# A change to a kernel

A Trainium2 kernel in raw Bass. Each change is traced through the code before it is run; then its result is given, and at the end why.

## The inputs

From the reference program:

~~~python
D_MODEL = 1024
BATCH = 1
SEQ = 1024
DEPTH = 1
DEC_BATCH = 8
DEC_SEQ = 1
PAST_LEN = 256
PAGE_SIZE = 128
SSM_INNER = 2 * D_MODEL
SSM_HEAD_DIM = 64
SSM_HEADS = SSM_INNER // SSM_HEAD_DIM
SSM_GROUPS = 4
SSM_STATE = 128
SSM_CONV = 4
SSM_CHUNK = 128
SSM_GN = SSM_GROUPS * SSM_STATE
SSM_CONV_DIM = SSM_INNER + 2 * SSM_GN
ATTN_HEAD_DIM = 64
ATTN_HEADS = D_MODEL // ATTN_HEAD_DIM
ATTN_KV_HEADS = 4
ATTN_WIDTH = ATTN_HEADS * ATTN_HEAD_DIM
IDX_HEADS = 4
IDX_DIM = 64
IDX_WEIGHT_SCALE = IDX_HEADS ** -0.5 * IDX_DIM ** -0.5
TOPK_MAX = 256
Q_BLOCK = 128
ROPE_THETA = 10000.0
FFN_HIDDEN = ((8 * D_MODEL + 3 * 256 - 1) // (3 * 256)) * 256
NORM_EPS = 1e-6
IN_SPLITS = (SSM_INNER, SSM_INNER, SSM_GN, SSM_GN, SSM_HEADS,
             ATTN_WIDTH, ATTN_KV_HEADS * ATTN_HEAD_DIM, ATTN_KV_HEADS * ATTN_HEAD_DIM,
             IDX_HEADS * IDX_DIM, IDX_DIM, IDX_HEADS, D_MODEL, D_MODEL)
IN_DIM = sum(IN_SPLITS)
kernel_name = 'ssd_dsa_gated_hybrid_step'
~~~

The reference program's inputs, by name, type and shape:

~~~text
x_prompt: float32 [1, 1024, 1024]
x_sample: float32 [8, 1, 1024]
cache_k: float32 [1, 20, 128, 4, 64]
cache_v: float32 [1, 20, 128, 4, 64]
cache_kidx: float32 [1, 20, 128, 64]
state_conv: float32 [1, 8, 3, 3072]
state_ssm: float32 [1, 8, 32, 64, 128]
page_table: int32 [8, 2]
c_prompt: float32 [1, 1024]
c_sample: float32 [8, 1024]
w_ada: float32 [1, 1024, 6144]
b_ada: float32 [1, 6144]
norm1_g: float32 [1, 1024]
w_in: float32 [1, 1024, 9060]
conv_w: float32 [1, 4, 3072]
conv_b: float32 [1, 3072]
dt_bias: float32 [1, 32]
a_log: float32 [1, 32]
d_skip: float32 [1, 32]
ssm_norm_g: float32 [1, 2048]
w_proj_ssm: float32 [1, 2048, 1024]
w_proj_attn: float32 [1, 1024, 1024]
w_out: float32 [1, 1024, 1024]
norm2_g: float32 [1, 1024]
w_ffn_in: float32 [1, 1024, 5632]
w_ffn_out: float32 [1, 2816, 1024]
final_g: float32 [1024]
~~~

## The kernel

This version passes the check below. Parts that the changes do not touch are left out, as marked.

~~~python
from contextlib import ExitStack
import concourse.bass as bass
from concourse import mybir
F32 = mybir.dt.float32
F32R = mybir.dt.float32r
I32 = mybir.dt.int32
BF16 = mybir.dt.bfloat16
ALU = mybir.AluOpType
ACT = mybir.ActivationFunctionType
AX = mybir.AxisListType
P = 128
D = 1024
SEQ, DEC = 1024, 8
NT = SEQ + DEC
TT = SEQ // P
KB = D // P
TC, CW = 3, NT // 3
EPS = 1e-6
INNER, HEADS, HD, GROUPS, NST, CONV = 2048, 32, 64, 4, 128, 4
# ... lines 20 to 22 left out
AH, KVH = 16, 4
# ... lines 24 to 27 left out
TOPK = min(256, SEQ // 4)
STOPK = min(256, SKEYS // 4)
FFN = 2816
FB = FFN // P
# ... lines 32 to 34 left out
ATT_SCALE = HD ** -0.5
# ... lines 36 to 40 left out
def rows_of(t):
    return P if t < TT else DEC
class Chip:
    pass
def weight_slabs(A):
# ... lines 46 to 54 left out
    for i in range(ADA_FIRST):
        add("ada", (k8(0), cols(A["w_ada"], 256 * i, 256)))
# ... lines 57 to 65 left out
            add("gates", (k8(0), cols(A["w_ada"], 256 * (ADA_FIRST + 2 * i + j), 256)))
    for g in range(GROUPS):
        n = f"g{g}" if g else "gates"
        for i in range(2):
            add(n, (k8(0), cols(A["w_in"], C_X + GW * g + 256 * i, 256)))
        add(n, (k8(0, P), cols(A["w_in"], C_B + P * g, P)), (k8(P, P), cols(A["w_in"], C_C + P * g, P)))
        n = f"g{g}"
        for i in range(2):
            add(n, (k8(0), cols(A["w_in"], C_Z + GW * g + 256 * i, 256)))
    return slabs, span
def ring_landed(K, n):
    return K.landed[n % RING], 16 * sum(len(K.slabs[m]) for m in range(n % RING, n + 1, RING))
def ring_load(K, eng, stage, used):
    first, last = K.span[stage]
    for n in range(first + RING, min(last + RING, len(K.slabs))):
        eng.wait_ge(*used(n - RING - first))
        for place, src in K.slabs[n]:
# ... lines 83 to 91 stand in the diff
        c_rows = sb("c_rows", [9, D])
        c_silu = sb("c_silu", [9, D])
# ... lines 94 to 106 stand in the diff
            sp.dma_start(c_rows[1:9, :], A["c_sample"]).then_inc(c_in, 16)
            sp.dma_start(K.ident[:], A["k_ident"]).then_inc(K.ident_in, 16)
            for n in range(RING):
# ... lines 110 to 198 stand in the diff
                r = rows_of(t)
# ... lines 200 to 260 stand in the diff
    n_slabs = last - first
    SMALL, QI, KK, V, Q0 = 0, 1, 2, 3, 4
    with ExitStack() as ctx:
        def sb(name, shape):
            return ctx.enter_context(nc.sbuf_tensor(name, shape, F32))
        stg = sb("stg", [P, 2, 9, 256])
        rot = sb("rot", [P, 2, 9, 256])
        tmp = sb("tmp", [P, 2, 256])
        gemm, out_of_ps = K.sem("qkv_in_psum"), K.sem("qkv_rows")
        t_a, t_b, rotated = K.sem("rope_cos_part"), K.sem("rope_sin_part"), K.sem("roped_tiles")
        dtT_ps, kept = K.sem("dtT_in_psum"), K.sem("sample_rows_kept")
        turned, moved = K.sem("qk_turned"), K.sem("qk_moved")
        ki_stored, k_stored, v_stored = (K.store_sem(n) for n in ("ki_stored", "k_stored", "v_stored"))
        block = ctx.enter_context(nc.Block())
        rope_cols = [(32, 1), (0, 4), (0, 4), None] + [(0, 4)] * 4
        roped_before = [9 * sum(1 for c in rope_cols[:s] if c) for s in range(n_slabs + 1)]
        def turns(s):
# ... lines 278 to 287 left out
            return [(lambda t, j=j: r[:, t, P * j:P * j + P], P,
                     [(full, T.qiT[:, j, :] if s == QI else T.qT[:, 2 * (s - Q0) + j, 0:SEQ])]) for j in range(2)]
        units = [(s, src, w, dst, h) for s in range(n_slabs) for src, w, dst in turns(s) for h in range(2)]
        units_before = [sum(1 for u in units if u[0] < s) for s in range(n_slabs + 1)]
        @block.sync
        def _(sp):
            for dst, name in ((K.cos, "k_cos"), (K.sin, "k_sin")):
                sp.dma_start(dst[:], A[name]).then_inc(K.const_in, 16)
            ring_load(K, sp, "qkv", lambda i: (gemm, 9 * i + 9) if i else (dtT_ps, 1))
        @block.gpsimd
        def _(pool):
            pool.wait_ge(rotated, roped_before[SMALL + 1])
            r = rot[:, SMALL % 2]
            pool.dma_start(A["kidx_prompt"][0, 0].rearrange("(t p) d -> p t d", p=P), r[:, 0:TT, 32:96]).then_inc(ki_stored, 16)
            pool.dma_start(A["kidx_sample"][0, :, 0], r[0:DEC, TT, 32:96]).then_inc(ki_stored, 16)
            pool.wait_ge(rotated, roped_before[KK + 1])
            r = rot[:, KK % 2]
            pool.dma_start(A["k_prompt"][0, 0].rearrange("(t p) g d -> p t (g d)", p=P), r[:, 0:TT, :]).then_inc(k_stored, 16)
            pool.dma_start(A["k_sample"][0, :, 0].rearrange("b g d -> b (g d)"), r[0:DEC, TT, :]).then_inc(k_stored, 16)
            pool.wait_ge(out_of_ps, 9 * (V + 1))
            pool.dma_start(A["v_prompt"][0, 0].rearrange("(t p) g d -> p t (g d)", p=P), T.v[:, 0:TT, :]).then_inc(v_stored, 16)
            pool.dma_start(A["v_sample"][0, :, 0].rearrange("b g d -> b (g d)"), T.v[0:DEC, TT, :]).then_inc(v_stored, 16)
            for done in (ki_stored, k_stored, v_stored):
                pool.wait_ge(done, 32)
        @block.scalar
        def _(act):
            def rows(s):
                for t in range(9):
                    r, n = rows_of(t), 100 if s == SMALL else 256
# ... lines 317 to 319 left out
                    dst = T.v[0:r, t, :] if s == V else stg[0:r, s % 2, t, 0:n]
                    nc.scalar.copy(dst, ps[0:r, (9 * s + t) % 4, 0:n]).then_inc(out_of_ps, 1)
            def turn_moves(s):
                for u in range(units_before[s], units_before[s + 1]):
                    _, _, _, places, h = units[u]
                    act.wait_ge(turned, u + 1)
                    for rows, dst in places:
                        mv = nc.scalar.copy(dst[:, 512 * h:512 * h + 512], ps[rows, 4 + u % 3, :])
                    mv.then_inc(moved, 1)
# ... lines 329 to 334 left out
        def _(dve):
            m = 0
            dve.wait_ge(K.const_in, 16 * 12)
            for s in range(n_slabs):
# ... lines 339 to 346 left out
                if s >= 2:
                    dve.wait_ge(turned, units_before[s - 1])
# ... lines 349 to 381 left out
        def _(pe):
            def gemm_slab(s):
# ... lines 384 to 386 left out
                pe.wait_ge(*ring_landed(K, n))
# ... lines 388 to 395 left out
            def turn_slab(s):
                for u in range(units_before[s], units_before[s + 1]):
                    _, src, w, _, h = units[u]
                    if u >= 3:
                        pe.wait_ge(moved, u - 2)
# ... lines 401 to 404 left out
                    mm.then_inc(turned, 1)
# ... lines 406 to 415 left out
BIAS_AT = [P * i * (i + 1) // 2 for i in range(TT + 1)]
def select(K, hT, T):
    nc, A, ps = K.nc, K.A, K.ps
    first, last = K.span["gates"]
    with ExitStack() as ctx:
        def sb(name, shape):
            return ctx.enter_context(nc.sbuf_tensor(name, shape, F32))
# ... lines 423 to 432 left out
        step = K.sem("select_step")
        score_step, score_done, picked = K.sem("score_step"), K.sem("score_done"), K.sem("keys_picked")
        mod_sum, mod_kept, mod_out = K.sem("mod_sums"), K.sem("mod_kept"), [K.store_sem(f"mod_stored{i}") for i in range(2)]
        block = ctx.enter_context(nc.Block())
# ... lines 437 to 453 left out
        def _(sp):
            def used(i):
                if i >= 24:
                    return xbc_sum, 2 * TC * (i - 23)
                return (mod_sum, 2 * (i // 3) + i % 3) if i % 3 else (gemm, 2 * TC * (i // 3 + 1))
            ring_load(K, sp, "gates", used)
        @block.gpsimd
        def _(pool):
# ... lines 462 to 466 left out
            for i in range(2, TT):
                L = P * (i + 1)
                sc = score[:, i % 2, 0:L]
# ... lines 470 to 479 left out
                v.tensor_tensor(sc[:, L - P:L], sc[:, L - P:L], K.diag_off[:], ALU.add).then_inc(score_done, 1)
        @block.tensor
        def _(pe):
            for kind, u in order:
# ... lines 484 to 494 left out
                else:
# ... lines 496 to 498 left out
                    if kind == "mod":
                        n = first + 3 * (u // 2) + 1 + u % 2
                        pe.wait_ge(*ring_landed(K, n))
# ... lines 502 to 506 left out
                    if kind == "xbc":
                        f, c = u // TC, u % TC
                        if u % (2 * TC) == 0:
                            pe.wait_ge(*ring_landed(K, first + 24 + f // 2))
# ... lines 511 to 525 left out
        def _(act):
            for kind, u in order:
                if kind == "index":
                    i, h = units[u]
                    L = P * (i + 1)
# ... lines 531 to 566 left out
        def _(dve):
# ... lines 568 to 576 left out
            for i in range(2, TT):
                L = P * (i + 1)
                sc, wk, e, cu = score[:, i % 2, 0:L], work[:, 0:L], eq[:, 0:L], cum[:, 0:L]
# ... lines 580 to 596 left out
def attend(K, T):
    nc, A, ps = K.nc, K.A, K.ps
    with ExitStack() as ctx:
        def sb(name, shape):
            return ctx.enter_context(nc.sbuf_tensor(name, shape, F32))
# ... lines 602 to 609 left out
        total, inv = sb("total", [P, 2, AH]), sb("inv", [P, 2, AH])
# ... lines 611 to 616 left out
        block = ctx.enter_context(nc.Block())
# ... lines 618 to 620 left out
        def chunks(i):
            L = P * (i + 1)
# ... lines 623 to 627 left out
        def _(sp):
            sp.dma_start(own_head[:], A["k_head"][0:AH, 0:D]).then_inc(head_in, 16)
# ... lines 630 to 662 left out
                events.append(("inv", tile(n) - 1, n))
# ... lines 664 to 666 left out
        for e, (kind, q, _) in enumerate(events):
# ... lines 668 to 673 left out
        def _(pe):
# ... lines 675 to 688 left out
            def turn(n):
                i = tile(n)
                pe.wait_ge(probs, n + 1)
                for q in range(turn_groups(n), turn_groups(n) + (1 if i < 4 else 2)):
                    e = seen["prob", q]
                    bank_free(pe, e)
                    b0 = 4 * (q - turn_groups(n))
                    for b in range(b0, min(b0 + 4, i + 1)):
                        mm = nc.tensor.transpose(ps[:, 4 + e % 3, P * (b - b0):P * (b - b0) + P],
                                                 prob[:, n % 2, P * b:P * b + P], K.ident[:])
                    mm.then_inc(t_ps, 1)
# ... lines 700 to 742 left out
        def _(dve):
            def logit(n):
                i = tile(n)
                L = P * (i + 1)
# ... lines 747 to 749 left out
                nc.vector.tensor_tensor_reduce(
                    out=prob[:, n % 2, 0:L], in0=ps[:, 2 * (n % 2):2 * (n % 2) + 2, :].rearrange("p a n -> p (a n)")[:, chunks(i)[0]:chunks(i)[0] + L],
                    in1=T.bias[:, BIAS_AT[i]:BIAS_AT[i] + L], scale=1.0, scalar=FAR, op0=ALU.add, op1=ALU.max,
                    accum_out=top[:, n % 2:n % 2 + 1]).then_inc(logits, 1)
# ... lines 754 to 767 left out
            def scale(i):
# ... lines 769 to 788 left out
        def _(act):
            e = 0
            def move(upto):
# ... lines 792 to 808 left out
            def exp(n):
                i, h = tile(n), n % AH
                L = P * (i + 1)
# ... lines 812 to 814 left out
                nc.scalar.activation(prob[:, n % 2, 0:L], prob[:, n % 2, 0:L], ACT.Exp, bias=nbias[:, n % 2:n % 2 + 1],
                                     scale=ATT_SCALE, accum_out=total[:, i % 2, h:h + 1]).then_inc(probs, 1)
# ... lines 817 to 821 left out
def attend_samples(K, T):
    nc, A, ps = K.nc, K.A, K.ps
    KP = 2
    with ExitStack() as ctx:
        def sb(name, shape, dt=F32):
            return ctx.enter_context(nc.sbuf_tensor(name, shape, dt))
# ... lines 828 to 841 left out
        stat = sb("sstat", [P, 4])
        table_in, who_in = K.sem("page_table_in"), K.sem("who_in")
        i_in, k_in, v_in = K.sem("index_pages_in"), K.sem("key_pages_in"), K.sem("value_pages_in")
        step = K.sem("sample_step")
# ... lines 846 to 851 left out
        block = ctx.enter_context(nc.Block())
# ... lines 853 to 1014 left out
def steps(K, S):
    nc, A, ps = K.nc, K.A, K.ps
    NC = TT * HEADS
    W = NC + DEC
    with ExitStack() as ctx:
        def sb(name, shape):
            return ctx.enter_context(nc.sbuf_tensor(name, shape, F32))
# ... lines 1022 to 1026 left out
        mod = sb("mod3", [9, 4 * D])
# ... lines 1028 to 1030 left out
        mod_in, modT_ps, modT_step = K.sem("mod3_in"), K.sem("modT_in_psum"), K.sem("modT_step")
        gate_ps, gate_done, gate_out = K.sem("gate_in_psum"), K.sem("gate_done"), K.sem("gate_stored")
        head_in, step = K.sem("head_in"), K.sem("dt_step")
# ... lines 1034 to 1036 left out
        block = ctx.enter_context(nc.Block())
        @block.sync
        def _(sp):
            sp.dma_start(head_x[:], A["k_head"]).then_inc(head_in, 16)
            sp.dma_start(mod[:], A["s_mod"]).then_inc(mod_in, 16)
            sp.dma_start(mod_bias[:], A["b_ada"][0, 2 * D:6 * D].partition_broadcast(9)).then_inc(mod_in, 16)
            sp.wait_ge(gate_done, 4)
            for b in range(4):
                r = P if b % 2 == 0 else DEC
                sp.dma_start(A["s_gates"][b, 0:r, :], gate_sb[0:r, b, :]).then_inc(gate_out, 16)
            sp.wait_ge(gate_out, 64)
# ... lines 1048 to 1064 left out
        def _(pool):
            pool.wait_ge(mod_in, 32)
            for c0, n in ((D, 2 * D), (0, D), (3 * D, D)):
                cols = slice(c0, c0 + n)
                nc.gpsimd.tensor_tensor(mod[:, cols], mod[:, cols], mod_bias[:, cols], ALU.add).then_inc(mod_done, 1)
# ... lines 1070 to 1147 left out
def ssm(K, hT, S):
    nc, A, ps = K.nc, K.A, K.ps
    first = K.span["g0"][0] - 3
    FBS = 6
    PW = CONV - 1 + NT
    with ExitStack() as ctx:
        def sb(name, shape):
            return ctx.enter_context(nc.sbuf_tensor(name, shape, F32))
# ... lines 1156 to 1177 left out
        stat = sb("ssm_stat", [P, 4, 2])
# ... lines 1179 to 1200 left out
        block = ctx.enter_context(nc.Block())
        here = [3, 3, 2, 2, 2, 2, 2, 2]
        before = [sum(here[:c]) for c in range(TT + 1)]
# ... lines 1204 to 1387 left out
            def turn(g, c):
                n = TT * g + c
                pe.wait_ge(ynormed, n + 1)
                pe.wait_ge(cb_done, 2 * min(n + 3, TT * (g + 1)))
                if c == TT - 1:
                    pe.wait_ge(yT_done, n)
                for j in range(4):
                    t = tr(ps[:, 0, P * j:P * j + P], y[:, c % 2, P * j:P * j + P], K.ident[:])
                t.then_inc(yT_ps, 1)
# ... lines 1397 to 1577 left out
        def _(dve):
# ... lines 1579 to 1607 left out
            for g in range(GROUPS):
# ... lines 1609 to 1724 left out
                def scale(c):
# ... lines 1726 to 1761 left out
class SplitRing:
    def __init__(self, K, ctx, kept):
# ... lines 1764 to 1766 left out
        self.raw = ctx.enter_context(nc.sbuf_tensor("w_raw", [P, 2, SLAB], F32))
# ... lines 1768 to 1771 left out
    def load(self, eng, n):
# ... lines 1773 to 1777 left out
        for at, src in parts:
            dst = self.raw[:, n % 2, :].rearrange("p (k n) -> p k n", n=256 if nk == KB else 512)
            w = src.shape[2]
            eng.dma_start(dst[:, 0:nk, at:at + w], src).then_inc(self.landed[n % 2], 16)
    def load_stage(self, eng, stage):
        first, last = self.span[stage]
# ... lines 1784 to 1796 left out
    def split_stage(self, pool, stage, used):
        first, last = self.span[stage]
# ... lines 1799 to 1807 left out
        mm = nc.tensor.matmul(out, al, bh, start=False, stop=(i == len(terms) - 1))
    return mm
def merge(K, W, merged):
    nc, A, ps = K.nc, K.A, K.ps
    first = W.span["merge"][0]
    PU = KB * TC
    NU = 3 * PU
    with ExitStack() as ctx:
        def sb(name, shape, dt=F32):
            return ctx.enter_context(nc.sbuf_tensor(name, shape, dt))
# ... lines 1818 to 1820 left out
        part = sb("m_part", [P, 2, CW])
# ... lines 1822 to 1824 left out
        block = ctx.enter_context(nc.Block())
# ... lines 1826 to 1828 left out
        def _(sp):
            for n in range(3):
                W.load(sp, n)
            W.load_stage(sp, "merge")
        @block.gpsimd
        def _(pool):
            W.split_slab(pool, first)
            W.split_stage(pool, "merge", lambda i: (gemm, 2 * TC * (i + 1)))
        @block.scalar
        def _(act):
            def load(q):
# ... lines 1840 to 1843 left out
                src = A["s_ssm"][KB * s:KB * s + KB] if s < 2 else A["s_att"]
# ... lines 1845 to 1915 left out
def project_out(K, W, merged, source):
    nc, A, ps = K.nc, K.A, K.ps
    first = W.span["out"][0]
    with ExitStack() as ctx:
        def sb(name, shape, dt=F32):
            return ctx.enter_context(nc.sbuf_tensor(name, shape, dt))
# ... lines 1922 to 1924 left out
        part = sb("o_part", [P, 2, 256])
        x_in, gate_in, gemm = K.sem("o_x_in"), K.sem("o_gate_in"), K.sem("o_sums")
        hi_done, split = K.sem("o_hi_done"), K.sem("o_split")
        part_done, added, out = K.sem("o_part_done"), K.sem("o_added"), K.sem("o_stored")
        block = ctx.enter_context(nc.Block())
# ... lines 1930 to 1932 left out
        def _(sp):
            for b in range(2):
                r = P if b == 0 else DEC
                sp.dma_start(gate[0:r, b, :], A["s_gates"][b, 0:r, :]).then_inc(gate_in, 16)
            for t in range(9):
                sp.dma_start(x[0:rows_of(t), t, :], source(t)).then_inc(x_in, 16)
            W.load_stage(sp, "out")
        @block.gpsimd
        def _(pool):
            W.split_stage(pool, "out", lambda i: (gemm, 9 * (i + 1)))
        @block.scalar
        def _(act):
            for t in range(9):
                nc.scalar.copy(hi[:, :, token_cols(t)], merged[:, :, token_cols(t)]).then_inc(hi_done, 1)
            for t in range(9):
                act.wait_ge(added, 27 + t + 1)
                act.dma_start(A["s_x1"][P * t:P * t + rows_of(t), :], x[0:rows_of(t), t, :]).then_inc(out, 16)
            act.wait_ge(out, 16 * 9)
        @block.tensor
        def _(pe):
            for s in range(4):
                wh, wl = W.pair(first + s)
                pe.wait_ge(W.split, first + s + 1)
                for t in range(9):
                    u, cols = 9 * s + t, token_cols(t)
                    if s == 0:
                        pe.wait_ge(split, t + 1)
                    if u >= 8:
                        pe.wait_ge(part_done, u - 7)
                    product(nc, ps[0:rows_of(t), u % 8, 0:256], [(hi[:, k, cols], lo[:, k, cols], wh[:, k, :], wl[:, k, :])
                                                                 for k in range(KB)]).then_inc(gemm, 1)
# ... lines 1964 to 1985 left out
def second_norm(K, W, x, hi, lo):
    nc, A, ps = K.nc, K.A, K.ps
    shift, scale = K.modT[:, 2, :, :], K.modT[:, 3, :, :]
    with ExitStack() as ctx:
        def sb(name, shape):
            return ctx.enter_context(nc.sbuf_tensor("n2" + name, shape, F32))
        xn = sb("xn", [P, 2, D])
        full = sb("full", [P, 2, KB, P])
        sq = sb("sq", [P, D])
        stat = sb("stat", [P, 4, 9])
        x_in, x_in_s = K.sem("n2x_in"), K.sem("n2x_in_odd")
        squared, mean, root, inv = K.sem("n2squared"), K.sem("n2mean"), K.sem("n2root"), K.sem("n2inv")
        scaled, turned, moved = K.sem("n2scaled"), K.sem("n2turned"), K.sem("n2moved")
        hi_done, split, extra = K.sem("n2hi"), K.sem("n2split"), K.sem("n2sample_step")
        x_ins = [x_in, x_in_s]
        block = ctx.enter_context(nc.Block())
        @block.sync
        def _(sp):
            for t in range(9):
                if t >= 2:
                    sp.wait_ge(squared, t - 1)
                sp.dma_start(x[0:rows_of(t), t, :], A["s_x1"][P * t:P * t + rows_of(t), :]).then_inc(x_ins[t % 2], 16)
        @block.scalar
        def _(act):
            def square(t):
                r = rows_of(t)
                act.wait_ge(x_ins[t % 2], 16 * (t // 2 + 1))
                if t:
                    act.wait_ge(squared, t)
                nc.scalar.activation(sq[0:r, :], x[0:r, t, :], ACT.Square,
                                     accum_out=stat[0:r, 0, t:t + 1]).then_inc(squared, 1)
                act.wait_ge(mean, t + 1)
                nc.scalar.activation(stat[0:r, 2, t:t + 1], stat[0:r, 1, t:t + 1], ACT.Sqrt).then_inc(root, 1)
            square(0)
            for t in range(TT):
# ... lines 2021 to 2023 left out
                for h in range(2):
                    act.wait_ge(turned, 2 * t + h + 1)
                    for j in range(4):
                        k = 4 * h + j
                        mv = nc.scalar.activation(full[:, t % 2, k, :], ps[:, 2 * (t % 2) + h, P * j:P * j + P],
                                                  ACT.Identity, bias=shift[:, k, 0:1], scale=scale[:, k, 0:1])
                    mv.then_inc(moved, 1)
        @block.vector
        def _(dve):
            v = nc.vector
            def divide(t):
                r = rows_of(t)
                dve.wait_ge(squared, t + 1)
                v.tensor_scalar(stat[0:r, 1, t:t + 1], stat[0:r, 0, t:t + 1], 1.0 / D, EPS, ALU.mult, ALU.add).then_inc(mean, 1)
                dve.wait_ge(root, t + 1)
                v.reciprocal(stat[0:r, 3, t:t + 1], stat[0:r, 2, t:t + 1]).then_inc(inv, 1)
                dve.wait_ge(inv, t + 1)
                if t >= 2:
                    dve.wait_ge(turned, 2 * (t - 1))
                v.tensor_scalar(xn[0:r, t % 2, :], x[0:r, t, :], stat[0:r, 3, t:t + 1], None, ALU.mult).then_inc(scaled, 1)
            def part(t):
                cols = slice(P * t, P * t + P)
                dve.wait_ge(moved, 2 * t + 2)
# ... lines 2047 to 2055 left out
            dve.wait_ge(turned, 2 * TT + 1)
            dve.wait_ge(split, TT - 1)
            hs, cols = full[:, 0, :, 0:DEC], slice(SEQ, NT)
            v.tensor_tensor(hs, ps[:, 4, 0:64].rearrange("p (k s) -> p k s", k=KB), scale[:, :, 1:9], ALU.mult).then_inc(extra, 1)
            dve.wait_ge(extra, 1)
            v.tensor_tensor(hs, hs, shift[:, :, 1:9], ALU.add).then_inc(extra, 1)
            dve.wait_ge(extra, 2)
            v.tensor_copy(hi[:, :, cols], hs).then_inc(extra, 1)
            dve.wait_ge(extra, 3)
            v.tensor_tensor(lo[:, :, cols], hs, hi[:, :, cols].bitcast(F32), ALU.subtract)
        @block.tensor
        def _(pe):
            for t in range(9):
                pe.wait_ge(scaled, t + 1)
                if t == TT:
# ... lines 2071 to 2073 left out
                    mm.then_inc(turned, 1)
                    break
                for h in range(2):
                    if t >= 2:
                        pe.wait_ge(moved, 2 * (t - 2) + h + 1)
# ... lines 2079 to 2082 left out
                    mm.then_inc(turned, 1)
def ffn(K, W, x, h_hi, h_lo):
    nc, A, ps = K.nc, K.A, K.ps
    first = W.span["ffn"][0]
    parts = ffn_parts()
    with ExitStack() as ctx:
        def sb(name, shape, dt=F32):
            return ctx.enter_context(nc.sbuf_tensor(name, shape, dt))
        a_hi, a_lo = sb("a_hi", [P, FPART, NT], F32R), sb("a_lo", [P, FPART, NT], F32R)
        silu, prod = sb("f_silu", [P, 2, CW]), sb("f_prod", [P, 2, CW])
        gate = sb("f_gate", [P, 2, D])
        fg = sb("final_g", [P, D])
        scaled = sb("f_scaled", [P, 2, 512])
        stat = sb("f_stat", [P, 4, 9])
        gate_in, g_in = K.sem("gate2_in"), K.sem("final_g_in")
        up, silu_done, act_done = K.sem("hidden_sums"), K.sem("silu_done"), K.sem("hidden_done")
        hi_done, split = K.sem("hidden_hi"), K.sem("hidden_split")
        down, free, added = K.sem("down_sums"), K.sem("down_bank_free"), K.sem("down_added")
        squared, mean, root, inv, done = (K.sem(n) for n in ("squared2", "mean2", "root2", "inv2", "y_done"))
        out = K.store_sem("y_stored")
        block = ctx.enter_context(nc.Block())
        @block.sync
        def _(sp):
            for b in range(2):
                r = P if b == 0 else DEC
                sp.dma_start(gate[0:r, b, :], A["s_gates"][2 + b, 0:r, :]).then_inc(gate_in, 16)
            sp.dma_start(fg[:], A["final_g"].partition_broadcast(P)).then_inc(g_in, 16)
            W.load_stage(sp, "ffn")
            for t in range(9):
                sp.wait_ge(done, t + 1)
                dst = A["y_prompt"][0, P * t:P * t + P, :] if t < TT else A["y_sample"][:, 0, :]
                sp.dma_start(dst, x[0:rows_of(t), t, :]).then_inc(out, 16)
            sp.wait_ge(out, 16 * 9)
        @block.gpsimd
        def _(pool):
            used, ups, downs = [], 0, 0
            for f0, nf in parts:
                used += [(up, ups + TC * (f + 1)) for f in range(nf)] + [(down, downs + 9), (down, downs + 18)]
                ups, downs = ups + TC * nf, downs + 18
            W.split_stage(pool, "ffn", used.__getitem__)
# ... lines 2123 to 2154 left out
        def _(act):
            for i in range(TC * FB):
# ... lines 2157 to 2159 left out
                nc.scalar.activation(silu[:, i % 2, :], ps[:, 2 * (i % 3), 0:CW], ACT.Silu).then_inc(silu_done, 1)
            for t in range(9):
                r = rows_of(t)
                act.wait_ge(added, 18 * len(parts) - 9 + t + 1)
                if t:
                    act.wait_ge(squared, t)
                nc.scalar.activation(ps[0:r, 4:6, :].rearrange("p a n -> p (a n)"), x[0:r, t, :], ACT.Square,
                                     accum_out=stat[0:r, 0, t:t + 1]).then_inc(squared, 1)
                act.wait_ge(mean, t + 1)
                nc.scalar.activation(stat[0:r, 2, t:t + 1], stat[0:r, 1, t:t + 1], ACT.Sqrt).then_inc(root, 1)
        @block.vector
        def _(dve):
            v = nc.vector
            def final(t):
                r = rows_of(t)
                dve.wait_ge(squared, t + 1)
                v.tensor_scalar(stat[0:r, 1, t:t + 1], stat[0:r, 0, t:t + 1], 1.0 / D, EPS, ALU.mult, ALU.add).then_inc(mean, 1)
                dve.wait_ge(root, t + 1)
                v.reciprocal(stat[0:r, 3, t:t + 1], stat[0:r, 2, t:t + 1]).then_inc(inv, 1)
                dve.wait_ge(inv, t + 1)
# ... lines 2180 to 2184 left out
            for f0, nf in parts:
                for f in range(nf):
                    for c in range(TC):
                        cols = slice(CW * c, CW * c + CW)
                        dve.wait_ge(silu_done, i + 1)
                        v.tensor_tensor(prod[:, i % 2, :], ps[:, 2 * (i % 3) + 1, 0:CW], silu[:, i % 2, :], ALU.mult).then_inc(act_done, 1)
# ... lines 2191 to 2193 left out
                        v.tensor_copy(a_hi[:, f, cols], prod[:, i % 2, :]).then_inc(hi_done, 1)
                        dve.wait_ge(hi_done, i + 1)
                        v.tensor_tensor(a_lo[:, f, cols], prod[:, i % 2, :], a_hi[:, f, cols].bitcast(F32), ALU.subtract).then_inc(split, 1)
                        i += 1
                last = f0 + nf == FB
                for h in range(2):
                    for t in range(9):
                        r, cols = rows_of(t), slice(512 * h, 512 * h + 512)
                        dve.wait_ge(down, d + 1)
                        v.tensor_tensor(scaled[0:r, d % 2, :], ps[0:r, 6 + d % 2, :], gate[0:r, t // TT, cols], ALU.mult).then_inc(free, 1)
# ... lines 2204 to 2206 left out
                        v.tensor_tensor(x[0:r, t, cols], x[0:r, t, cols], scaled[0:r, d % 2, :], ALU.add).then_inc(added, 1)
                        d += 1
                        if last and h and t:
                            final(t - 1)
            final(8)
def program(nc, A):
    K = Chip()
    K.nc, K.A = nc, A
    K.slabs, K.span = weight_slabs(A)
    A["s_sig"] = nc.dram_tensor("s_sig", (2 * KB, P, NT), F32, kind="Internal").ap()
    A["s_att"] = nc.dram_tensor("s_att", (KB, P, NT), F32, kind="Internal").ap()
    A["s_ssm"] = nc.dram_tensor("s_ssm", (2 * KB, P, SEQ), F32, kind="Internal").ap()
    A["s_x1"] = nc.dram_tensor("s_x1", (NT, D), F32, kind="Internal").ap()
    A["s_xbc"] = nc.dram_tensor("s_xbc", (6, P, NT), F32, kind="Internal").ap()
    A["s_mod"] = nc.dram_tensor("s_mod", (9, 4 * D), F32, kind="Internal").ap()
    A["s_gates"] = nc.dram_tensor("s_gates", (4, P, D), F32, kind="Internal").ap()
    with ExitStack() as ctx:
        def sb(name, shape, into=None):
            return (into or ctx).enter_context(nc.sbuf_tensor(name, shape, F32))
        K.lent = []
        kept = lambda name: ctx.enter_context(nc.semaphore(name))
# ... lines 2228 to 2230 left out
        def retire():
            with nc.Block() as block:
                @block.sync
                def _(sp):
                    for s in K.lent:
                        sp.sem_clear(s)
# ... lines 2237 to 2239 left out
        K.sem = lend
        stores = {n: kept(n) for n in (
            "ki_stored", "k_stored", "v_stored", "tail_rows_stored", "states_stored", "final_stored",
            "old_conv_rows_stored", "y_stored", "gate_out0", "gate_out1", "conv_state_in", "states_in",
            "ssm_yT_stored0", "ssm_yT_stored1",
            "mod_stored0", "mod_stored1")}
        K.store_sem = stores.__getitem__
        K.ps = ctx.enter_context(nc.psum_tensor("ps", [P, 8, 512], F32))
        K.landed = [kept(f"slab_landed{i}") for i in range(RING)]
        K.ident_in, K.const_in = kept("ident_in"), kept("const_in")
        K.ident = sb("ident", [P, P])
        K.vecs = sb("vecs", [P, 152])
        K.modT = sb("modT", [P, 4, KB, 9])
        K.cT = sb("cT", [P, KB, 9])
        K.ysT = sb("ysT", [P, INNER // P, DEC])
        xp, xs = A["x_prompt"][0], A["x_sample"][:, 0]
        def x_tile(t):
            return xp[P * t:P * t + P, :] if t < TT else xs
        with ExitStack() as first:
            K.ring = sb("ring", [P, RING, SLAB], first)
# ... lines 2260 to 2268 stand in the diff
                T.v = sb("v", [P, TT + 1, KVH * HD], att)
                T.wi = sb("wi", [P, TT + 1, IH], att)
                T.q_s, T.k_s = sb("q_s", [DEC, D], att), sb("k_s", [DEC, KVH * HD], att)
                T.qi_s, T.ki_s = sb("qi_s", [DEC, IH * HD], att), sb("ki_s", [DEC, HD], att)
                T.dt_raw, T.dtT_raw = K.dt_raw, K.dtT_raw
                with ExitStack() as keys:
                    T.kT = sb("kT", [P, KVH, SEQ], keys)
                    T.bias = keys.enter_context(nc.sbuf_tensor("sel_bias", [P, BIAS_AT[TT]], BF16))
                    with ExitStack() as index:
                        T.kiT, T.qiT = sb("kiT", [P, SEQ], index), sb("qiT", [P, 2, SEQ], index)
                        with ExitStack() as rope:
                            K.cos, K.sin = (sb(n, [P, TT + 1, HD], rope) for n in ("cos", "sin"))
                            project(K, hT, T)
                        select(K, hT, T)
                    attend(K, T)
                attend_samples(K, T)
            retire()
            with ExitStack() as rec:
# ... lines 2287 to 2291 left out
                ssm(K, hT, S)
            retire()
        with ExitStack() as second:
            W = SplitRing(K, second, lambda name: second.enter_context(nc.semaphore(name)))
            with ExitStack() as mix:
                merged = sb("merged", [P, KB, NT], mix)
                merge(K, W, merged)
                project_out(K, W, merged, x_tile)
            with ExitStack() as mlp:
                x1 = sb("x1", [P, 9, D], mlp)
                h_hi, h_lo = (mlp.enter_context(nc.sbuf_tensor(n, [P, KB, NT], F32R)) for n in ("h_hi", "h_lo"))
# ... lines 2303 to 2307 left out
_OUTS = [("y_prompt", (1, SEQ, D)), ("y_sample", (DEC, 1, D)),
         ("k_prompt", (1, 1, SEQ, KVH, HD)), ("v_prompt", (1, 1, SEQ, KVH, HD)), ("kidx_prompt", (1, 1, SEQ, HD)),
# ... lines 2310 to 2312 left out
def shape_constants():
# ... lines 2314 to 2317 left out
    inv = f(10000.0) ** (-np.arange(half, dtype=f) / f(half))
    pos = np.concatenate([np.arange(SEQ), np.full(P, PAST)]).astype(f)
    ang = (pos[:, None] * inv[None, :]).astype(f)
# ... lines 2321 to 2340 left out
    arrays, A = {}, {}
# ... lines 2342 to 2345 left out
        A[name] = nc.dram_tensor(f"in_{name}", a.shape, _mybir.dt.from_np(a.dtype), kind="ExternalInput").ap()
    for name, shape in _OUTS:
        A[name] = nc.dram_tensor(f"out_{name}", shape, F32, kind="ExternalOutput").ap()
# ... lines 2349 to 2351 left out
~~~

## The check

Each version is built for the chip and then run in the instruction-level simulator with its race detector on. The run must end, and the outputs must be finite and agree with the reference within bounds. A version can fail by a data race, a semaphore race, a deadlock, NaN or inf, wrong values, a read of memory that it has not written, or a refusal by the build. The simulator fills memory that was never written with NaN and refuses most reads of bytes that still belong to an earlier tile.

## Change 1, to the kernel above

~~~diff
--- before.py
+++ after.py
@@ -83,9 +83,11 @@
             eng.dma_start(place(K.ring[:, n % RING, :]), src).then_inc(K.landed[n % RING], 16)
 def slab_of(K, n, k=KB):
     return K.ring[:, n % RING, :].rearrange("p (k n) -> p k n", k=k)
-def modulation(K):
+def first_norm(K, hT, source):
     nc, A, ps = K.nc, K.A, K.ps
     first, last = K.span["ada"]
+    n_slabs = last - first
+    SUMS, VECS, MODT, TURNS = 0, 2, 3, 4
     with ExitStack() as ctx:
         def sb(name, shape):
             return ctx.enter_context(nc.sbuf_tensor(name, shape, F32))
@@ -94,13 +96,20 @@
         cT = K.cT
         mod = sb("mod", [9, 2 * D])
         vec_rows = sb("vec_rows", [P, 2, P])
-        c_in, vec_in, mod_b = K.sem("c_in"), K.sem("vec_in"), K.sem("mod_bias_in")
+        x = sb("n1x", [P, 9, D])
+        xn = sb("n1xn", [P, 2, D])
+        sq = sb("n1sq", [P, D])
+        stat = sb("n1stat", [P, 4, 9])
+        c_in, vec_in, mod_b, x_in = K.sem("c_in"), K.sem("vec_in"), K.sem("mod_bias_in"), [K.sem(f"x_in{i}") for i in range(3)]
         silu_done, cT_ps, cT_done = K.sem("c_silu_done"), K.sem("cT_in_psum"), K.sem("cT_done")
-        vec_ps = K.sem("vec_in_psum")
+        vec_ps, vecs_done = K.sem("vec_in_psum"), K.sem("vecs_done")
         prod, summed = K.sem("mod_product"), K.sem("mod_summed")
-        modT_ps, modT_done = K.sem("modT_in_psum"), K.sem("modT_done")
-        step = K.sem("mod_vector_step")
+        modT_ps, modT_step = K.sem("modT_in_psum"), K.sem("modT_step")
+        squared, mean, root, inv = K.sem("n1squared"), K.sem("n1mean"), K.sem("n1root"), K.sem("n1inv")
+        scaled, turned = K.sem("n1scaled"), K.sem("n1turned")
+        low_moved, high_moved, extra = K.sem("n1low_moved"), K.sem("n1high_moved"), K.sem("n1sample_step")
         block = ctx.enter_context(nc.Block())
+        turns_before = [2, 2, 2, 2, 1, 0, 0, 0]
         @block.sync
         def _(sp):
             sp.dma_start(c_rows[0:1, :], A["c_prompt"]).then_inc(c_in, 16)
@@ -110,89 +119,23 @@
                 for place, src in K.slabs[n]:
                     sp.dma_start(place(K.ring[:, n, :]), src).then_inc(K.landed[n], 16)
             sp.dma_start(mod[:, :], A["b_ada"][0, 0:2 * D].partition_broadcast(9)).then_inc(mod_b, 16)
+            ring_load(K, sp, "ada", lambda i: (prod, i + 1))
+        @block.gpsimd
+        def _(pool):
+            for t in range(9):
+                pool.dma_start(x[0:rows_of(t), t, :], source(t)).then_inc(x_in[t % 3], 16)
             rows = ((0, 0, A["conv_w"][0].rearrange("i (b p) -> (i b) p", p=P), 96),
                     (0, 96, A["conv_b"][0].rearrange("(b p) -> b p", p=P), 24),
                     (1, 0, A["norm1_g"][0].rearrange("(b p) -> b p", p=P), 8),
                     (1, 8, A["norm2_g"][0].rearrange("(b p) -> b p", p=P), 8),
                     (1, 16, A["ssm_norm_g"][0].rearrange("(b p) -> b p", p=P), 16))
             for part, r0, src, n in rows:
-                sp.dma_start(vec_rows[r0:r0 + n, part, :], src).then_inc(vec_in, 16)
+                pool.dma_start(vec_rows[r0:r0 + n, part, :], src).then_inc(vec_in, 16)
             for dst, name in ((K.le, "k_le"), (K.gt, "k_gt"), (K.ones, "k_ones"), (K.diag_off, "k_diag_off")):
-                sp.dma_start(dst[:], A[name]).then_inc(K.const_in, 16)
+                pool.dma_start(dst[:], A[name]).then_inc(K.const_in, 16)
             for i, name in enumerate(("dt_bias", "a_log", "d_skip")):
-                sp.dma_start(K.heads_row[:, i, :], A[name][0].partition_broadcast(P)).then_inc(K.const_in, 16)
-                sp.dma_start(K.heads_col[:, i:i + 1], A[name][0].unsqueeze(1)).then_inc(K.const_in, 16)
-            ring_load(K, sp, "ada", lambda i: (prod, i + 1))
-        @block.scalar
-        def _(act):
-            act.wait_ge(c_in, 32)
-            nc.scalar.activation(c_silu[:], c_rows[:], ACT.Silu).then_inc(silu_done, 1)
-        @block.tensor
-        def _(pe):
-            pe.wait_ge(K.ident_in, 16)
-            pe.wait_ge(silu_done, 1)
-            for k in range(KB):
-                mm = nc.tensor.transpose(ps[:, 7, 9 * k:9 * k + 9], c_silu[:, P * k:P * k + P], K.ident[0:9, 0:9])
-            mm.then_inc(cT_ps, 1)
-            pe.wait_ge(cT_done, 1)
-            for n in range(first, last):
-                i = n - first
-                pe.wait_ge(*ring_landed(K, n))
-                if i >= 2:
-                    pe.wait_ge(summed, i - 1)
-                for k in range(KB):
-                    mm = nc.tensor.matmul(ps[0:9, i % 2, 0:256], cT[:, k, :], slab_of(K, n)[:, k, :],
-                                          start=(k == 0), stop=(k == KB - 1))
-                mm.then_inc(prod, 1)
-            pe.wait_ge(vec_in, 80)
-            nc.tensor.transpose(ps[:, 4, 0:120], vec_rows[0:120, 0, :], K.ident[0:120, 0:120])
-            nc.tensor.transpose(ps[:, 4, 120:152], vec_rows[0:32, 1, :], K.ident[0:32, 0:32]).then_inc(vec_ps, 1)
-            pe.wait_ge(summed, last - first)
-            for a, part in enumerate((0, 1)):
-                for k in range(KB):
-                    mm = nc.tensor.transpose(ps[:, 5, (8 * a + k) * 9:(8 * a + k) * 9 + 9],
-                                             mod[:, D * part + P * k:D * part + P * k + P], K.ident[0:9, 0:9])
-            mm.then_inc(modT_ps, 1)
-        @block.vector
-        def _(dve):
-            dve.wait_ge(cT_ps, 1)
-            nc.vector.tensor_copy(cT[:].rearrange("p k s -> p (k s)"), ps[:, 7, 0:72]).then_inc(cT_done, 1)
-            dve.wait_ge(mod_b, 16)
-            for i in range(last - first):
-                dve.wait_ge(prod, i + 1)
-                nc.vector.tensor_tensor(mod[:, 256 * i:256 * i + 256], ps[0:9, i % 2, 0:256],
-                                        mod[:, 256 * i:256 * i + 256], ALU.add).then_inc(summed, 1)
-            dve.wait_ge(vec_ps, 1)
-            nc.vector.tensor_copy(K.vecs[:], ps[:, 4, 0:152]).then_inc(step, 1)
-            dve.wait_ge(modT_ps, 1)
-            nc.vector.tensor_copy(K.modT[:, 0:2].rearrange("p a k s -> p (a k s)"), ps[:, 5, 0:144]).then_inc(step, 1)
-            dve.wait_ge(step, 2)
-            sc = K.modT[:, 1, :, :]
-            nc.vector.tensor_scalar(sc, sc, 1.0, None, ALU.add).then_inc(step, 1)
-            dve.wait_ge(step, 3)
-            g = K.vecs[:, 120:128].unsqueeze(2).to_broadcast([P, KB, 9])
-            nc.vector.tensor_tensor(sc, sc, g, ALU.mult)
-def norm_stage(K, tag, which, hT, source):
-    nc, ps = K.nc, K.ps
-    with ExitStack() as ctx:
-        def sb(name, shape):
-            return ctx.enter_context(nc.sbuf_tensor(tag + name, shape, F32))
-        x = sb("x", [P, 3, D])
-        xn = sb("xn", [P, 2, D])
-        sq = sb("sq", [P, D])
-        stat = sb("stat", [P, 4, 9])
-        x_in = [K.sem(f"{tag}x_in{i}") for i in range(3)]
-        squared, mean, root, inv = K.sem(tag + "squared"), K.sem(tag + "mean"), K.sem(tag + "root"), K.sem(tag + "inv")
-        scaled, turned, moved = K.sem(tag + "scaled"), K.sem(tag + "turned"), K.sem(tag + "moved")
-        extra = K.sem(tag + "sample_scaled")
-        block = ctx.enter_context(nc.Block())
-        @block.sync
-        def _(sp):
-            for t in range(9):
-                if t >= 3:
-                    sp.wait_ge(scaled, t - 2)
-                    sp.wait_ge(squared, t - 2)
-                sp.dma_start(x[0:rows_of(t), t % 3, :], source(t)).then_inc(x_in[t % 3], 16)
+                pool.dma_start(K.heads_row[:, i, :], A[name][0].partition_broadcast(P)).then_inc(K.const_in, 16)
+                pool.dma_start(K.heads_col[:, i:i + 1], A[name][0].unsqueeze(1)).then_inc(K.const_in, 16)
         @block.scalar
         def _(act):
             def square(t):
@@ -200,61 +143,128 @@
                 act.wait_ge(x_in[t % 3], 16 * (t // 3 + 1))
                 if t:
                     act.wait_ge(squared, t)
-                nc.scalar.activation(sq[0:r, :], x[0:r, t % 3, :], ACT.Square,
-                                     accum_out=stat[0:r, 0, t:t + 1]).then_inc(squared, 1)
+                nc.scalar.activation(sq[0:r, :], x[0:r, t, :], ACT.Square, accum_out=stat[0:r, 0, t:t + 1]).then_inc(squared, 1)
                 act.wait_ge(mean, t + 1)
                 nc.scalar.activation(stat[0:r, 2, t:t + 1], stat[0:r, 1, t:t + 1], ACT.Sqrt).then_inc(root, 1)
-            def move(t):
-                for h in range(2):
-                    act.wait_ge(turned, 2 * t + h + 1)
-                    for j in range(4):
-                        k = 4 * h + j
-                        mv = nc.scalar.activation(hT[:, k, P * t:P * t + P], ps[:, 2 * (t % 2) + h, P * j:P * j + P],
-                                                  ACT.Identity, bias=K.modT[:, 2 * which, k, 0:1],
-                                                  scale=K.modT[:, 2 * which + 1, k, 0:1])
-                    mv.then_inc(moved, 1)
+            def move_high(t):
+                act.wait_ge(turned, 2 * t + 2)
+                nc.scalar.copy(hT[:, 4:8, P * t:P * t + P],
+                               ps[:, TURNS + 2 * (t % 2) + 1, :].rearrange("p (k n) -> p k n", k=4)).then_inc(high_moved, 1)
+            act.wait_ge(c_in, 32)
+            nc.scalar.activation(c_silu[:], c_rows[:], ACT.Silu).then_inc(silu_done, 1)
             square(0)
             for t in range(TT):
                 square(t + 1)
-                move(t)
+                move_high(t)
+            act.wait_ge(modT_step, 3)
+            act.wait_ge(low_moved, TT)
+            act.wait_ge(high_moved, TT)
+            for k in range(4, KB):
+                nc.scalar.activation(hT[:, k, 0:SEQ], hT[:, k, 0:SEQ], ACT.Identity, bias=K.modT[:, 0, k, 0:1],
+                                     scale=K.modT[:, 1, k, 0:1])
         @block.vector
         def _(dve):
-            for t in range(9):
+            v = nc.vector
+            def divide(t):
                 r = rows_of(t)
                 dve.wait_ge(squared, t + 1)
-                nc.vector.tensor_scalar(stat[0:r, 1, t:t + 1], stat[0:r, 0, t:t + 1], 1.0 / D, EPS,
-                                        ALU.mult, ALU.add).then_inc(mean, 1)
+                v.tensor_scalar(stat[0:r, 1, t:t + 1], stat[0:r, 0, t:t + 1], 1.0 / D, EPS, ALU.mult, ALU.add).then_inc(mean, 1)
                 dve.wait_ge(root, t + 1)
-                nc.vector.reciprocal(stat[0:r, 3, t:t + 1], stat[0:r, 2, t:t + 1]).then_inc(inv, 1)
+                v.reciprocal(stat[0:r, 3, t:t + 1], stat[0:r, 2, t:t + 1]).then_inc(inv, 1)
                 dve.wait_ge(inv, t + 1)
                 if t >= 2:
                     dve.wait_ge(turned, 2 * (t - 1))
-                nc.vector.tensor_scalar(xn[0:r, t % 2, :], x[0:r, t % 3, :], stat[0:r, 3, t:t + 1], None,
-                                        ALU.mult).then_inc(scaled, 1)
+                v.tensor_scalar(xn[0:r, t % 2, :], x[0:r, t, :], stat[0:r, 3, t:t + 1], None, ALU.mult).then_inc(scaled, 1)
+            def move_low(t):
+                dve.wait_ge(turned, 2 * t + 1)
+                v.tensor_copy(hT[:, 0:4, P * t:P * t + P],
+                              ps[:, TURNS + 2 * (t % 2), :].rearrange("p (k n) -> p k n", k=4)).then_inc(low_moved, 1)
+            def add_bias(i):
+                dve.wait_ge(prod, i + 1)
+                v.tensor_tensor(mod[:, 256 * i:256 * i + 256], ps[0:9, SUMS + i % 2, 0:256],
+                                mod[:, 256 * i:256 * i + 256], ALU.add).then_inc(summed, 1)
+            dve.wait_ge(cT_ps, 1)
+            v.tensor_copy(cT[:].rearrange("p k s -> p (k s)"), ps[:, VECS, 0:72]).then_inc(cT_done, 1)
+            dve.wait_ge(mod_b, 16)
+            divide(0)
+            t = 0
+            for i in range(n_slabs):
+                for _ in range(turns_before[i]):
+                    if t + 1 < 9:
+                        divide(t + 1)
+                    if t < TT:
+                        move_low(t)
+                    t += 1
+                add_bias(i)
+            dve.wait_ge(vec_ps, 1)
+            v.tensor_copy(K.vecs[:], ps[:, VECS, 0:152]).then_inc(vecs_done, 1)
+            dve.wait_ge(modT_ps, 1)
+            v.tensor_copy(K.modT[:, 0:2].rearrange("p a k s -> p (a k s)"), ps[:, MODT, 0:144]).then_inc(modT_step, 1)
+            dve.wait_ge(vecs_done, 1)
+            dve.wait_ge(modT_step, 1)
+            sc = K.modT[:, 1, :, :]
+            v.tensor_scalar(sc, sc, 1.0, None, ALU.add).then_inc(modT_step, 1)
+            dve.wait_ge(modT_step, 2)
+            g = K.vecs[:, 120:128].unsqueeze(2).to_broadcast([P, KB, 9])
+            v.tensor_tensor(sc, sc, g, ALU.mult).then_inc(modT_step, 1)
+            dve.wait_ge(modT_step, 3)
+            dve.wait_ge(low_moved, TT)
+            for k in range(4):
+                v.tensor_scalar(hT[:, k, 0:SEQ], hT[:, k, 0:SEQ], K.modT[:, 1, k, 0:1], K.modT[:, 0, k, 0:1],
+                                ALU.mult, ALU.add)
             dve.wait_ge(turned, 2 * TT + 1)
             hs = hT[:, :, SEQ:NT]
-            nc.vector.tensor_tensor(hs, ps[:, 4, 0:64].rearrange("p (k s) -> p k s", k=KB),
-                                    K.modT[:, 2 * which + 1, :, 1:9], ALU.mult).then_inc(extra, 1)
+            v.tensor_tensor(hs, ps[:, TURNS, 0:64].rearrange("p (k s) -> p k s", k=KB),
+                            K.modT[:, 1, :, 1:9], ALU.mult).then_inc(extra, 1)
             dve.wait_ge(extra, 1)
-            nc.vector.tensor_tensor(hs, hs, K.modT[:, 2 * which, :, 1:9], ALU.add).then_inc(extra, 1)
+            v.tensor_tensor(hs, hs, K.modT[:, 0, :, 1:9], ALU.add)
         @block.tensor
         def _(pe):
-            for t in range(9):
+            tr = nc.tensor.transpose
+            def turn(t):
                 pe.wait_ge(scaled, t + 1)
+                if t >= 2:
+                    pe.wait_ge(low_moved, t - 1)
+                    if t < TT:
+                        pe.wait_ge(high_moved, t - 1)
                 if t == TT:
                     for k in range(KB):
-                        mm = nc.tensor.transpose(ps[:, 4, 8 * k:8 * k + 8], xn[0:DEC, t % 2, P * k:P * k + P],
-                                                 K.ident[0:DEC, 0:DEC])
+                        mm = tr(ps[:, TURNS, 8 * k:8 * k + 8], xn[0:DEC, t % 2, P * k:P * k + P], K.ident[0:DEC, 0:DEC])
                     mm.then_inc(turned, 1)
-                    break
+                    return
                 for h in range(2):
-                    if t >= 2:
-                        pe.wait_ge(moved, 2 * (t - 2) + h + 1)
                     for j in range(4):
                         k = 4 * h + j
-                        mm = nc.tensor.transpose(ps[:, 2 * (t % 2) + h, P * j:P * j + P],
-                                                 xn[:, t % 2, P * k:P * k + P], K.ident[:])
+                        mm = tr(ps[:, TURNS + 2 * (t % 2) + h, P * j:P * j + P], xn[:, t % 2, P * k:P * k + P], K.ident[:])
                     mm.then_inc(turned, 1)
+            pe.wait_ge(K.ident_in, 16)
+            pe.wait_ge(silu_done, 1)
+            for k in range(KB):
+                mm = tr(ps[:, VECS, 9 * k:9 * k + 9], c_silu[:, P * k:P * k + P], K.ident[0:9, 0:9])
+            mm.then_inc(cT_ps, 1)
+            pe.wait_ge(cT_done, 1)
+            t = 0
+            for i in range(n_slabs):
+                for _ in range(turns_before[i]):
+                    turn(t)
+                    t += 1
+                n = first + i
+                pe.wait_ge(*ring_landed(K, n))
+                if i >= 2:
+                    pe.wait_ge(summed, i - 1)
+                for k in range(KB):
+                    mm = nc.tensor.matmul(ps[0:9, SUMS + i % 2, 0:256], cT[:, k, :], slab_of(K, n)[:, k, :],
+                                          start=(k == 0), stop=(k == KB - 1))
+                mm.then_inc(prod, 1)
+            pe.wait_ge(vec_in, 80)
+            tr(ps[:, VECS, 0:120], vec_rows[0:120, 0, :], K.ident[0:120, 0:120])
+            tr(ps[:, VECS, 120:152], vec_rows[0:32, 1, :], K.ident[0:32, 0:32]).then_inc(vec_ps, 1)
+            pe.wait_ge(summed, n_slabs)
+            for part in range(2):
+                for k in range(KB):
+                    mm = tr(ps[:, MODT, (8 * part + k) * 9:(8 * part + k) * 9 + 9],
+                            mod[:, D * part + P * k:D * part + P * k + P], K.ident[0:9, 0:9])
+            mm.then_inc(modT_ps, 1)
 def project(K, hT, T):
     nc, A, ps = K.nc, K.A, K.ps
     first, last = K.span["qkv"]
@@ -2260,9 +2270,8 @@
             K.le, K.gt, K.ones, K.diag_off = (sb(n, [P, P], first) for n in ("le", "gt", "ones", "diag_off"))
             K.heads_row, K.heads_col = sb("heads_row", [P, 3, HEADS], first), sb("heads_col", [HEADS, 3], first)
             K.dt_raw, K.dtT_raw = sb("dt_raw", [P, TT, HEADS], first), sb("dtT_raw", [HEADS, DEC], first)
-            modulation(K)
             hT = sb("hT", [P, KB, NT], first)
-            norm_stage(K, "n1", 0, hT, x_tile)
+            first_norm(K, hT, x_tile)
             with ExitStack() as att:
                 T = Chip()
                 T.qT = sb("qT", [P, KB, NT], att)
~~~

### Trace

1. The hunks, in order.
 - `modulation` becomes `first_norm(K, hT, source)`, with PSUM banks SUMS 0 and 1, VECS 2, MODT 3, TURNS 4 to 7.
 - New SBUF: `x` [P,9,D], `xn`, `sq`, `stat`. New semaphores: three `x_in`, `vecs_done`, `modT_step`, `low_moved`, `high_moved` and others. `turns_before = [2,2,2,2,1,0,0,0]`.
 - SP keeps the `c` rows, identity, ring and bias loads. The gpsimd queue takes the nine x tiles, five `vec_rows` loads and ten constant loads.
 - The old `norm_stage`, with its SP waits on `scaled` and `squared`, is removed.
 - ACT squares, moves high halves to `hT[:, 4:8]`, then applies the affine in place.
 - DVE interleaves `divide`, `move_low` and `add_bias`, then prepares `modT`, then applies the low affine and the sample columns.
 - PE interleaves `turn` with the slab matmuls.
 - `program` allocates `hT` first and makes one call.

2. Space. `hT` is 8*1032*4 = 33024 bytes per partition, and `x` is 36864, `xn` 8192, `sq` 4096. These are live beside the ring and small tiles, before the attention tiles exist. The full total depends on RING and SLAB, whose lines are left out, and nothing printed suggests that the limit is near.

3. Does the interleave deadlock? The loop covers 2+2+2+2+1 = 9 turns on both PE and DVE. First trip: DVE runs `divide(0)`, giving scaled 1, then `divide(1)` and `move_low(0)` at turned 1. `divide(2)` needs turned 2, which turn 0 supplies. `move_low(1)` needs turned 3, which turn 1 supplies after scaled 2. PE then runs slab 0 and raises `prod` to 1 for `add_bias(0)`. ACT runs square 0, square 1, move_high 0 (turned 2), square 2, move_high 1 (turned 4), so `squared` reaches 3 before `divide(2)` needs it.
 Middle trip, i=2: PE turn 4 needs scaled 5, low_moved 3 and high_moved 3. `divide(4)` sits at DVE's t=3 in trip i=1, before `add_bias(1)`; `move_low(2)` precedes it. ACT's move_high 2 needs turned 6 from turn 2, already issued.
 Last: DVE at i=3 does `divide(8)` on turned 14 and `move_low(7)` on turned 15; at i=4 it does neither. PE turn 8 needs scaled 9 and low_moved 7. No cycle appears.

4. PSUM. Turn t even uses banks 4 and 5, odd uses 6 and 7. Turn 2 rewrites bank 4 after low_moved 1 and bank 5 after high_moved 1; turn 8 rewrites bank 4 only, after low_moved 7, which covers tile 6. Its missing high wait does not matter because it does not touch bank 5. DVE reads banks 4 and 6 while ACT reads 5 and 7. Bank 2 holds cT first; PE waits `cT_done` 1 before it later writes the vector transposes there. SUMS rewrites wait `summed` i-1. Every pair is ordered.

5. `xn` and `sq`. `divide(t)` writes `xn[:, t % 2]` after turned 2(t-1), which is exactly the last half of turn t-2. At t=8 that is 14, turn 6. `sq` is rewritten after `squared` t. The old tile rotation in x is gone, since each t has its own slot.

6. `modT` and the affine. DVE's copy, add 1.0 and multiply raise `modT_step` to 1, 2, 3, each waited before the next use. `vecs_done` guards `K.vecs`. ACT waits `modT_step` 3 and `high_moved` 8 before rewriting `hT[:, 4:8, 0:SEQ]`; DVE waits 3 and `low_moved` 8 for blocks 0 to 3. The sample columns SEQ to NT are separate and wait turned 17 = 2*8+1. Operands are SBUF or PSUM on ACT and DVE, with pointer scalars of matching F32, so they are legal. The in-place forms use identical input and output ranges.

7. Constants. `vec_in` collects 5*16 and PE waits 80. `const_in` collects ten on gpsimd plus cos and sin from SP; `project` waits 16*12. Both wait for the full total, so which DMA contributed which increment is immaterial.

8. The x loads: does `x_in` identify the tile? The gpsimd code is `pool.dma_start(x[0:rows_of(t), t, :], source(t)).then_inc(x_in[t % 3], 16)` for t = 0 to 8, with no wait between. Tiles 0, 3 and 6 all increment `x_in[0]`; 1, 4, 7 increment `x_in[1]`; 2, 5, 8 increment `x_in[2]`. ACT consumes with `act.wait_ge(x_in[t % 3], 16 * (t // 3 + 1))`: tile 0 waits 16, tile 3 waits 32, tile 6 waits 48.
 The old code issued tile 3 only after scaled 1 and squared 1, so tile 0 had already been waited for and read. That ordering went with the removed block.

9. Could queue order save it? All nine are on one gpsimd queue. The Trainium skill's DMA page says that the sixteen engines finish independently, each posting its own +1, and that nothing orders DMAs across engines. It names this very pattern: with two DMAs in flight on one semaphore, an early engine's completions from the later one fill the count of the earlier one. Concretely, `x_in[0]` can stand at 16 with fifteen increments from tile 0 and one from tile 3, while one engine's partitions of `x[:, 0, :]` have not landed. The wait for 16 is then met by different increments.

10. Does another wait close it? `square(0)` has `x_in[0]` as its only link to the load, and the preceding wait for `c_in` concerns other DMAs. DVE's `scaled` write reads `x` only through `squared`, so it inherits the same weakness. Nothing separates tile 3's issue from ACT's wait for 16. Only tiles 6, 7 and 8, which wait for the complete totals of 48, are sound. Separate x slots remove overwriting but not the ambiguity.

11. Weighing. Space, PSUM, interleave and `modT` ordering hold. The fault is three unfenced loads per `x_in` semaphore with intermediate thresholds of 16 and 32. The same uncertainty leaves the read of `x` unordered with its load, a data race in consequence, but the earliest ambiguity is in the semaphore itself, present on every schedule. The forecast is that the race detector reports a semaphore race on `x_in`.

Verdict before the run: it fails with a semaphore race (chance of passing: 6 in 100).

### Result

The version failed with a semaphore race.

~~~text
SemaphoreRace: Activation (I-107) waits for semaphore $124 x_in0 >= 16, which can be met by Pool (I-78) (incremented it to 16) and also by Pool (I-84) (incremented it to 48): on hardware the wait may pass after either.
~~~

## Trying a fix

Step 8 found this fault. `x_in0 >= 16` is the wait of `square(0)`. Pool I-78 is the load of tile 0; Pool I-84, six loads on and bringing 48, is tile 6. Each load must follow the wait on its predecessor; `squared` supplies that without extra semaphores.

~~~diff
--- before.py
+++ after.py
@@ -124,4 +124,6 @@
         def _(pool):
             for t in range(9):
+                if t >= 3:
+                    pool.wait_ge(squared, t - 2)
                 pool.dma_start(x[0:rows_of(t), t, :], source(t)).then_inc(x_in[t % 3], 16)
             rows = ((0, 0, A["conv_w"][0].rearrange("i (b p) -> (i b) p", p=P), 96),
~~~

`squared` reaches t - 2 only after `square(t - 3)`, hence after its `x_in` wait, so all three semaphores carry one load at a time. The vector and constant loads now sit behind `squared` 6, but nothing before that count needs them: PE asks for `vec_in` after all turns. Tile t's load needs only earlier squares, so no cycle appears. No space or semaphore is added. A fault hidden behind this one is the remaining risk. Chance of passing: 88 in 100.

The patched version stopped with an error in the simulator.

~~~text
RuntimeError: Attempt to update semaphore #120 const_in but it's being used by a software dma
~~~

### A second try, on top of the first

The semaphore race on `x_in0` is no longer reported; another fault now shows. The message says that `const_in`, semaphore 120, was updated while a software DMA used it, and names no instruction. Change 1 moved ten `const_in` loads to `pool`, whose DMAs are the software ones. The other printed increments are SP's loads of `k_cos` and `k_sin` in `project`, two more of the 12 that `16 * 12` expects, so those are the likely update. The repair must keep both kinds of DMA off one semaphore. `vec_in` and `x_in` come from `K.sem`; `retire` has SP clear `K.lent`, which likely holds them, and whether the simulator allows that on a semaphore of a software DMA is left open here. All three groups therefore go to SP, ahead of the `ada` ring loads. The merged stage and its nine x slots stay.

~~~diff
--- before.py
+++ after.py
@@ -120,11 +120,8 @@
                     sp.dma_start(place(K.ring[:, n, :]), src).then_inc(K.landed[n], 16)
             sp.dma_start(mod[:, :], A["b_ada"][0, 0:2 * D].partition_broadcast(9)).then_inc(mod_b, 16)
-            ring_load(K, sp, "ada", lambda i: (prod, i + 1))
-        @block.gpsimd
-        def _(pool):
             for t in range(9):
                 if t >= 3:
-                    pool.wait_ge(squared, t - 2)
-                pool.dma_start(x[0:rows_of(t), t, :], source(t)).then_inc(x_in[t % 3], 16)
+                    sp.wait_ge(squared, t - 2)
+                sp.dma_start(x[0:rows_of(t), t, :], source(t)).then_inc(x_in[t % 3], 16)
             rows = ((0, 0, A["conv_w"][0].rearrange("i (b p) -> (i b) p", p=P), 96),
                     (0, 96, A["conv_b"][0].rearrange("(b p) -> b p", p=P), 24),
@@ -133,10 +130,11 @@
                     (1, 16, A["ssm_norm_g"][0].rearrange("(b p) -> b p", p=P), 16))
             for part, r0, src, n in rows:
-                pool.dma_start(vec_rows[r0:r0 + n, part, :], src).then_inc(vec_in, 16)
+                sp.dma_start(vec_rows[r0:r0 + n, part, :], src).then_inc(vec_in, 16)
             for dst, name in ((K.le, "k_le"), (K.gt, "k_gt"), (K.ones, "k_ones"), (K.diag_off, "k_diag_off")):
-                pool.dma_start(dst[:], A[name]).then_inc(K.const_in, 16)
+                sp.dma_start(dst[:], A[name]).then_inc(K.const_in, 16)
             for i, name in enumerate(("dt_bias", "a_log", "d_skip")):
-                pool.dma_start(K.heads_row[:, i, :], A[name][0].partition_broadcast(P)).then_inc(K.const_in, 16)
-                pool.dma_start(K.heads_col[:, i:i + 1], A[name][0].unsqueeze(1)).then_inc(K.const_in, 16)
+                sp.dma_start(K.heads_row[:, i, :], A[name][0].partition_broadcast(P)).then_inc(K.const_in, 16)
+                sp.dma_start(K.heads_col[:, i:i + 1], A[name][0].unsqueeze(1)).then_inc(K.const_in, 16)
+            ring_load(K, sp, "ada", lambda i: (prod, i + 1))
         @block.scalar
         def _(act):
~~~

No Pool DMA remains in `first_norm`, and all twelve `const_in` increments come from SP, as before the change. The new risk is a deadlock, since the ring refills now follow SP's wait for `squared` 6. That count needs `divide(4)` and turn 3, both in trip 1, and so only slab 0, which SP loads before any wait. The refills then meet `prod` as before. Only a further hidden fault would fail it. Chance of passing: 93 in 100.

The patched version passed the check.

The run confirms that both reported faults are gone; no chip ran it. The patch cures the race but over-orders: loads wait for squares, and ring refills queue behind them. It gives up the Pool queue and early x loads. "Each load must follow the wait on its predecessor" is false: a semaphore per tile would do. Moving `vec_in` and `x_in` rests on a guess at left-out lines and was not tested alone.

## Why change 1 failed

The Trainium skill's DMA page gives the rule for the race: one semaphore per in-flight slot. It also says that a DMA issued from Pool is a software one. The refusal of `const_in` rests on the simulator's message.

Before the change, `sp.wait_ge(scaled, t - 2)` and `sp.wait_ge(squared, t - 2)` held load t until tile t - 3 had been waited for and read. Giving each tile its own x slot dropped those waits.

The second fault also came with the change. The simulator refuses another queue's increment of a semaphore that a software DMA is using. All printed `K.const_in` loads were on SP before; the change put ten on Pool and left the `k_cos` and `k_sin` loads on SP, so one semaphore likely met both kinds. The total of `16 * 12` does not help, because the refusal concerns who updates the semaphore.

The same page reports stale data on trn2 where two DMAs in flight share one semaphore, so a chip could read stale parts of `x`; this kernel is not run there.

The trace in hindsight. The forecast was right. Steps 8 to 10 decided it and hold: three loads per semaphore, intermediate thresholds of 16 and 32, and the removed waits. The message pairs the first increment with the one to 48, where step 9 used tile 3; both follow from the same cause. Step 7 counted `const_in` correctly but called it immaterial which DMA contributed which increment. The first try's run speaks against that: once the race was gone, an update of `const_in` was refused because a software DMA was using it, most likely an update by one of the SP loads. Step 2 rested on left-out lines for the space total; the patched version, with the same SBUF tiles printed, passes the build.

To carry over. When a rotating load buffer is widened so that its reuse waits disappear, check whether those waits also kept one DMA in flight per semaphore; while several loads on one semaphore are in flight, an intermediate threshold does not show which of them has landed. When loads move to the Pool queue, check also that no other queue still increments their semaphore.
